# A change to a kernel

A Trainium2 kernel in Tile. Each change is traced through the code before it is run; then its result is given, and at the end why.

## The inputs

From the reference program:

~~~python
D_MODEL = 1024
BATCH = 1
SEQ = 512
DEPTH = 2
CHUNK = 64
HEAD_DIM = 64
QBLOCK = 128
ROPE_THETA = 10000.0
EPS = 1e-6
NEG = -1e30
A_HEADS = 8
IDX_HEADS = 4
IDX_DIM = 64
IDX_TOPK_MAX = 256
B_HEADS = 8
B_PAST_CHUNKS = 8
B_REL_CLIP = 256
C_HEADS = 8
D_HEADS = 8
D_KV_HEADS = 2
D_GROUP = D_HEADS // D_KV_HEADS
D_WINDOW = 128
D_WINDOW_CHUNKS = -(-D_WINDOW // CHUNK)
D_FF = 2816
CONV_WIDTH = 3
N_EVEN = (DEPTH + 1) // 2
N_ODD = DEPTH // 2
EVEN_SPLITS = (A_HEADS * HEAD_DIM, A_HEADS * HEAD_DIM, A_HEADS * HEAD_DIM,
               IDX_HEADS * IDX_DIM, IDX_DIM, IDX_HEADS,
               B_HEADS * HEAD_DIM, B_HEADS * HEAD_DIM, B_HEADS * HEAD_DIM)
ODD_SPLITS = (C_HEADS * HEAD_DIM, C_HEADS * HEAD_DIM, C_HEADS * HEAD_DIM, C_HEADS,
              D_HEADS * HEAD_DIM, D_KV_HEADS * HEAD_DIM, D_KV_HEADS * HEAD_DIM)
EVEN_IN = sum(EVEN_SPLITS)
ODD_IN = sum(ODD_SPLITS)
EVEN_OUT = (A_HEADS + B_HEADS) * HEAD_DIM
_drawn_inputs = setup_inputs
def setup_inputs(seed: int = 0) -> dict:
    key = jax.random.key(seed)
    ks = jax.random.split(key, 17)
    f32 = jnp.float32
    nrm = lambda k, shape, s: jax.random.normal(k, shape, f32) * s
    return {
        'x': nrm(ks[0], (BATCH, SEQ, D_MODEL), 1.0),
        'norm_mix_g': 1.0 + nrm(ks[1], (DEPTH, D_MODEL), 0.1),
        'norm_ffn_g': 1.0 + nrm(ks[2], (DEPTH, D_MODEL), 0.1),
        'norm_out_g': 1.0 + nrm(ks[3], (D_MODEL,), 0.1),
        'even_w_in': nrm(ks[4], (N_EVEN, D_MODEL, EVEN_IN), D_MODEL ** -0.5),
        'even_w_out': nrm(ks[5], (N_EVEN, EVEN_OUT, D_MODEL), EVEN_OUT ** -0.5),
        'idx_k_ln_g': 1.0 + nrm(ks[6], (N_EVEN, IDX_DIM), 0.1),
        'idx_k_ln_b': nrm(ks[7], (N_EVEN, IDX_DIM), 0.02),
        'rel_bias': nrm(ks[8], (N_EVEN, B_HEADS, 2 * B_REL_CLIP + 1), 0.5),
        'odd_w_in': nrm(ks[9], (N_ODD, D_MODEL, ODD_IN), D_MODEL ** -0.5),
        'odd_w_out': nrm(ks[10], (N_ODD, ODD_OUT, D_MODEL), ODD_OUT ** -0.5),
        'forget_b': jax.random.uniform(ks[11], (N_ODD, C_HEADS), f32, 1.0, 5.0),
        'sinks': nrm(ks[12], (N_ODD, D_HEADS), 1.0),
        'ffn_w_up': nrm(ks[13], (DEPTH, D_MODEL, 2 * D_FF), D_MODEL ** -0.5),
        'ffn_conv_w': nrm(ks[14], (DEPTH, CONV_WIDTH, 2 * D_FF), CONV_WIDTH ** -0.5),
        'ffn_conv_b': nrm(ks[15], (DEPTH, 2 * D_FF), 0.02),
        'ffn_w_down': nrm(ks[16], (DEPTH, D_FF, D_MODEL), D_FF ** -0.5),
    }
def setup_inputs(seed=0):
    import zlib
    import numpy as np
    out = dict(_drawn_inputs(seed))
    spreads = {}
    factors = {'idx_k_ln_b': 4.264, 'sinks': 8.0}
    for name, (base, spread) in spreads.items():
        noise = np.random.default_rng([zlib.crc32(name.encode()), seed]).standard_normal(out[name].shape)
        drawn = base * np.exp(spread * noise) if base else spread * noise
        out[name] = jnp.asarray(drawn.astype(out[name].dtype))
    for name, factor in factors.items():
        out[name] = (out[name] * factor).astype(out[name].dtype)
    return out
~~~

## The kernel

This version passes the check below. Parts that the changes do not touch are left out, as marked.

~~~python
from contextlib import ExitStack
import numpy as np
import concourse.bass as bass
import concourse.tile as tile
from concourse import mybir
from concourse.masks import make_identity
from concourse._compat import with_exitstack
F32 = mybir.dt.float32
F32R = mybir.dt.float32r
AF = mybir.ActivationFunctionType
OP = mybir.AluOpType
PSUM = bass.MemoryType.PSUM
D = 1024
SEQ = 512
NT = SEQ // 128
KD = D // 128
HD = 64
# ... lines 18 to 20 left out
BIG = 1e30
TOPK = 128
NC_FF = 2 * NFF
def stream_plan():
    plan = []
    for g in range(4):
        plan.append(("i", g))
    for g in range(4):
        plan.append(("vB", g))
    for p in range(4):
        plan.append(("qB", p))
        plan.append(("kB", p))
    for nm in ("A1", "vA", "A2"):
        for g in range(4):
            plan.append((nm, g))
    for half in ("oB", "oA"):
        for n in range(2):
            for g in range(2):
                plan.append((half, n, g))
    plan += ffn_plan(0)
    for g in range(4):
        plan.append(("d", g))
    for g in range(4):
        plan.append(("vC", g))
    for p in range(4):
        plan.append(("qC", p))
        plan.append(("kC", p))
    for g in range(4):
        plan.append(("qD", g))
    for half in ("oC", "oD"):
        for n in range(2):
            for g in range(2):
                plan.append((half, n, g))
    plan += ffn_plan(1)
    return plan
def ffn_plan(layer):
    plan = []
    for j in range(NFF):
        plan.append(("g", layer, j))
        plan.append(("u", layer, j))
    for n in range(2):
        for g in range(NFF // 2):
            plan.append(("w", layer, n, g))
    return plan
PLAN = stream_plan()
WIDE = [k for k in PLAN if k[0] not in ("i", "d")]
WIDE_AT = {k: i for i, k in enumerate(WIDE)}
NI = 324
ND = 264
@with_exitstack
def trunk(ctx, tc, a, out):
    nc = tc.nc
    cp = ctx.enter_context(tc.tile_pool(name="const", bufs=1))
    hp = ctx.enter_context(tc.tile_pool(name="resid", bufs=1))
    xp = ctx.enter_context(tc.tile_pool(name="xt", bufs=1))
    wp = ctx.enter_context(tc.tile_pool(name="wts", bufs=4))
    sp = ctx.enter_context(tc.tile_pool(name="scr", bufs=2))
    smp = ctx.enter_context(tc.tile_pool(name="small", bufs=8))
    acc = ctx.enter_context(tc.tile_pool(name="acc", bufs=4, space=PSUM))
    ps2 = ctx.enter_context(tc.tile_pool(name="ps2", bufs=2, space=PSUM))
    def bank(tag, shape=(128, 512)):
        pool = acc if tag == "acc" else ps2
        return pool.tile(list(shape), F32, name=tag, tag=tag)
    h = [hp.tile([128, D], F32, name=f"h{t}") for t in range(NT)]
    for t in range(NT):
        nc.sync.dma_start(h[t], a["x"][t * 128:(t + 1) * 128, :])
    ident = cp.tile([128, 128], F32, name="ident")
# ... lines 88 to 96 stand in the diff
            self.ready = {}
        def issue(self):
            key = PLAN[self.pos]
            self.pos += 1
            if key[0] == "i":
                src, w = a["w_i"][key[1]], 2 * NI
            elif key[0] == "d":
                src, w = a["w_d"][key[1]], 2 * ND
            else:
                src, w = a["w"][WIDE_AT[key]], 1024
            raw = wp.tile([128, 1024], F32, name="raw", tag="raw", bufs=2)
            nc.sync.dma_start(raw[:, :w], src)
            hi = wp.tile([128, 1024], F32R, name="whi", tag="whi")
# ... lines 110 to 112 left out
            self.ready[key] = (hi, lo)
        def ahead(self, n):
            while len(self.ready) < n and self.pos < len(PLAN):
                self.issue()
        def get(self, key, ncol):
            while key not in self.ready:
                self.issue()
            hi, lo = self.ready.pop(key)
# ... lines 121 to 126 stand in the diff
        nc.tensor.matmul(o, ll, rh, start=False, stop=stop)
    xT = [xp.tile([128, KD, SEQ], F32R, name=f"xT{i}") for i in range(2)]
    def hilo(dh, dl, src):
        nc.scalar.activation(dh, src, AF.Copy)
        nc.vector.tensor_tensor(dl, src, dh.bitcast(F32), OP.subtract)
    def load_gain(i):
        g = cp.tile([128, D], F32, name="gain", tag="gain")
        nc.sync.dma_start(g, a["gains"][i:i + 1, :].partition_broadcast(128))
        return g
    epsc = cp.tile([128, 1], F32, name="epsc")
    nc.vector.memset(epsc, EPS)
    def inv_root(dst, v):
        nc.scalar.activation(dst, v, AF.Sqrt, bias=epsc)
        nc.vector.reciprocal(dst, dst)
    def normed(t, g):
        xn = sp.tile([128, D], F32, name="scr", tag="scr")
        ms = smp.tile([128, 1], F32, name="ms", tag="s1")
        nc.scalar.activation(xn, h[t], AF.Square, scale=1.0 / 32.0, accum_out=ms)
        rs = smp.tile([128, 1], F32, name="rs", tag="s1")
# ... lines 146 to 165 stand in the diff
        def piece(t):
            if t == 0:
                hold["w"] = [W.get((name, g), ncol) for g in range(4)]
            tok_piece(hold["w"], t, ncol, evac)
        return [lambda t=t: piece(t) for t in range(NT)]
    def chan_tile(key):
        W.ahead(2)
        wh, wl = W.get(key, 128)
# ... lines 174 to 179 stand in the diff
        t1, t2 = tmp[:, 0, :nh], tmp[:, 1, :nh]
        c = ropeC[:, t, which, :]
        s = ropeS[:, t, which, :]
        if len(c.shape) == 2:
            c = c[:, None, :].to_broadcast([128, nh, HD])
            s = s[:, None, :].to_broadcast([128, nh, HD])
            nc.vector.tensor_tensor(t1, src, c, OP.mult)
            nc.vector.tensor_tensor(t2[:, :, 0:32], src[:, :, 32:64], s[:, :, 0:32], OP.mult)
            nc.vector.tensor_tensor(t2[:, :, 32:64], src[:, :, 0:32], s[:, :, 32:64], OP.mult)
        else:
            n2 = nh // 2
            c = c[:, :, None, :].to_broadcast([128, 2, n2, HD])
            s = s[:, :, None, :].to_broadcast([128, 2, n2, HD])
# ... lines 193 to 195 left out
            nc.vector.tensor_tensor(v1, sv, c, OP.mult)
            nc.vector.tensor_tensor(v2[:, :, :, 0:32], sv[:, :, :, 32:64], s[:, :, :, 0:32], OP.mult)
            nc.vector.tensor_tensor(v2[:, :, :, 32:64], sv[:, :, :, 0:32], s[:, :, :, 32:64], OP.mult)
        for d in (dst if isinstance(dst, list) else [dst]):
            nc.gpsimd.tensor_tensor(d, t1, t2, OP.add)
    def add_resid(t, n, o):
        hs = h[t][:, n * 512:(n + 1) * 512]
# ... lines 203 to 228 stand in the diff
        Ls = [P[:, 64 * i * (i + 1):64 * (i + 1) * (i + 2)] for i in range(NT)]
        for i in range(NT):
            w = 128 * (i + 1)
            s = bank("s")[:, :w]
            q0, q1 = [qk[r0:r0 + 64, b, 0, i * 128:w] for b in range(2)]
            k0, k1 = [qk[r0:r0 + 64, b, 1, 0:w] for b in range(2)]
            mm3(s, q0, q1, k0, k1, True, True)
            L = Ls[i]
            nc.vector.tensor_tensor_reduce(out=L, in0=s, in1=bias[i], scale=1.0, scalar=3e38,
                                           op0=OP.add, op1=OP.min, accum_out=nm[:, i:i + 1])
            nc.scalar.activation(L, L, AF.Exp, scale=-1.0, bias=nm[:, i:i + 1],
                                 accum_out=sm[:, i:i + 1])
        rs = smp.tile([128, NT], F32, name="rs4", tag="s4")
        nc.vector.reciprocal(rs, sm)
# ... lines 243 to 252 stand in the diff
                where[j] = off
                for i in range(j, NT):
                    nc.tensor.transpose(pt[:, off:off + 128], Ls[i][:, j * 128:(j + 1) * 128], ident)
                    off += 128
            th = mp.tile([128, 512], F32R, name="PTh", tag="PTh", bufs=3)
            tl = mp.tile([128, 512], F32R, name="PTl", tag="PTl", bufs=3)
# ... lines 259 to 271 stand in the diff
        Y = job["pair"]["Y"]
        r = slice(64 * e, 64 * e + 64)
        nc.scalar.activation(Y[r], o[64 * (1 - e):64 * (1 - e) + 64], AF.Copy)
        nc.vector.tensor_tensor(Y[r], o[r], Y[r], OP.add)
        if e == 1:
            y = job["pair"]["y"] = mp.tile([128, 2, 512], F32R, name="yT", tag="yT", bufs=5 if ybufs == 2 else 4)
            hilo(y[:, 0], y[:, 1], Y)
    def evac_v(VS, nh):
        def f(t, o):
            ov = o.rearrange("p (h d) -> p h d", h=nh)
            hilo(VS[:, t, :, 0, :], VS[:, t, :, 1, :], ov)
        return f
    def chan_pair(mp, qkey, kkey, store):
        def q():
            qk = mp.tile([128, 2, 2, SEQ], F32R, name="qk", tag="qk", bufs=3)
            store["qk"] = qk
            o = chan_tile(qkey)
            nc.scalar.activation(qk[:, 0, 0], o, AF.Copy, scale=-0.125)
            nc.vector.scalar_tensor_tensor(qk[:, 1, 0], o, -0.125, qk[:, 0, 0].bitcast(F32),
                                           op0=OP.mult, op1=OP.subtract)
        def k():
            qk = store["qk"]
            o = chan_tile(kkey)
            hilo(qk[:, 0, 1], qk[:, 1, 1], o)
        return [q, k]
    gain = load_gain(0)
    W.ahead(1)
# ... lines 299 to 309 stand in the diff
            raw = mp.tile([128, 5, HD], F32, name="ir", tag="Y", bufs=2)
            nc.scalar.activation(raw[:, 0:4].rearrange("p a d -> p (a d)"), o[:, 0:256], AF.Copy)
            nc.vector.tensor_copy(wi[:, t, :], o[:, 320:324])
            st6 = smp.tile([128, 6], F32, name="st6", tag="s6")
            mv = smp.tile([128, 2], F32, name="mv", tag="s2")
            nc.vector.bn_stats(st6, o[:, 256:320])
            nc.vector.bn_aggr(mv, st6)
            rstd = smp.tile([128, 1], F32, name="rstd", tag="s1")
            inv_root(rstd, mv[:, 1:2])
            kk = raw[:, 4]
# ... lines 320 to 336 stand in the diff
        work = {}
        def idx_scores(i):
            w = 128 * (i + 1)
            wk = mp.tile([128, w], F32, name=f"wk{i}", tag=f"wk{i}")
            work[i] = wk
            tmp = mp.tile([128, 2, 512], F32, name="P", tag="P", bufs=2)
            for hh in range(4):
                r0 = 64 * (hh % 2)
                s = bank("s")[:, :w]
                mm3(s, iq[r0:r0 + 64, 0, hh // 2, i * 128:w], iq[r0:r0 + 64, 1, hh // 2, i * 128:w],
                    ik[r0:r0 + 64, 0, 0, 0:w], ik[r0:r0 + 64, 1, 0, 0:w], True, True)
                rl = tmp[:, hh % 2, :w]
                nc.scalar.activation(rl, s, AF.Relu)
                if hh == 0:
                    nc.vector.tensor_scalar(wk, rl, wi[:, i, 0:1], 0.0, op0=OP.mult, op1=OP.add)
                else:
                    nc.vector.scalar_tensor_tensor(wk, rl, wi[:, i, hh:hh + 1], wk, op0=OP.mult, op1=OP.add)
            nc.gpsimd.memset(wk[0:64, w - 64:w], -BIG)
        def topk(i):
# ... lines 356 to 360 left out
            nc.vector.tensor_scalar(wk, wk, -2e38, BIG, op0=OP.is_gt, op1=OP.mult)
            nc.gpsimd.memset(wk[0:64, 128 * i + 64:128 * i + 128], BIG)
        def bias_b(hh):
            def f():
                T = mp.tile([128, 512], F32, name="T", tag="T", bufs=2)
                nc.gpsimd.dma_start(T, a["relb"][hh])
                nc.gpsimd.tensor_scalar(T, T, -1.0, 1.0, op0=OP.mult, op1=OP.mult)
                nc.gpsimd.memset(T[0:64, 448:512], BIG)
                return [T[:, 384 - 128 * i:512] for i in range(NT)]
            return f
        pairs = [{} for _ in range(8)]
        VA = {}
        qkA = {}
        def evac_vA(t, o):
            if t == 0:
                VA["t"] = mp.tile([128, NT, 8, 2, HD], F32R, name="VS", tag="VS", bufs=1)
            evac_v(VA["t"], 8)(t, o)
        def evac_A(half):
            def f(t, o):
# ... lines 380 to 395 stand in the diff
        for i in range(1, NT):
            idx_scores(i)
        fills = []
        for p in range(1, 4):
            fills += chan_pair(mp, ("qB", p), ("kB", p), pairs[p])
        fills += tok_group("A1", 512, evac_A(0))
        fill_b = [fills[n:n + 1] for n in range(6)] + [fills[6:8], fills[8:10]]
        fv = tok_group("vA", 512, evac_vA)
        f2 = tok_group("A2", 512, evac_A(1))
        fill_a = [fv, f2[:2], f2[2:3], f2[3:]]
        items = [("B", hh, fill_b[hh]) for hh in range(8)] + \
                [("A", hh, fill_a[hh] if hh < 4 else []) for hh in range(8)]
# ... lines 408 to 439 stand in the diff
            fp = st.enter_context(tc.tile_pool(name=f"ffn{layer}", bufs=1))
            cw = fp.tile([128, NC_FF, 4], F32, name="cw")
            nc.gpsimd.dma_start(cw, a["conv"][layer])
            act = [fp.tile([128, 2, SEQ], F32R, name=f"act{j}") for j in range(NFF)]
            def conv(o, c, dst):
                nc.scalar.activation(dst, o, AF.Identity, scale=cw[:, c, 2:3], bias=cw[:, c, 3:4])
                nc.vector.scalar_tensor_tensor(dst[:, 1:], o[:, :SEQ - 1], cw[:, c, 1:2], dst[:, 1:],
# ... lines 447 to 458 stand in the diff
            for n in range(2):
                os_ = [bank("acc") for t in range(NT)]
                tail = NFF // 2 - (3 if n == 1 else 0)
                for g in range(tail):
                    W.ahead(2)
                    wh, wl = W.get(("w", layer, n, g), 512)
                    for t in range(NT):
                        for k in range(2):
                            kk = 2 * g + k
                            mm3(os_[t], act[kk][:, 0, t * 128:(t + 1) * 128], act[kk][:, 1, t * 128:(t + 1) * 128],
                                wh[:, k, :], wl[:, k, :], kk == 0, kk == NFF - 1)
                rest = [W.get(("w", layer, n, g), 512) for g in range(tail, NFF // 2)]
                for t in range(NT):
                    for g in range(tail, NFF // 2):
                        wh, wl = rest[g - tail]
                        for k in range(2):
# ... lines 475 to 480 stand in the diff
    gain2 = {}
# ... lines 482 to 488 stand in the diff
        fb = cp.tile([128, 8], F32, name="fb")
        nc.gpsimd.dma_start(fb, a["forget_b"].partition_broadcast(128))
        nsink = cp.tile([128, 8], F32, name="nsink")
        sink = cp.tile([128, 8], F32, name="sink")
        nc.gpsimd.dma_start(sink, a["sinks"].partition_broadcast(128))
        nc.vector.tensor_scalar(nsink, sink, -1.0, None, op0=OP.mult)
        dmask = mp.tile([128, 256], F32, name="dmask")
        nc.vector.memset(dmask, 0.0)
        nc.vector.memset(dmask[0:64, 192:256], BIG)
        nc.vector.memset(dmask[64:128, 0:64], BIG)
        tri = mp.tile([128, SEQ], F32R, name="tri", tag="yT", bufs=4)
        trif = mp.tile([128, SEQ], F32, name="trif", tag="Y")
        nc.gpsimd.memset(trif, 1.0)
        nc.gpsimd.affine_select(out=trif, in_=trif, pattern=[[1, SEQ]], compare_op=OP.is_ge, fill=0.0,
                                base=0, channel_multiplier=-1)
        nc.vector.tensor_copy(tri, trif)
        kdT = mp.tile([128, 2, SEQ], F32R, name="kdT")
        VD = mp.tile([128, NT, 2, 2, HD], F32R, name="VD")
        zf = cp.tile([128, NT, 8], F32, name="zf")
# ... lines 508 to 518 stand in the diff
        lf = cp.tile([128, NT, 8], F32, name="lf")
        nc.vector.tensor_scalar(e1, zf, -1.0, None, op0=OP.mult)
        nc.vector.tensor_tensor(e1, e1, zf, OP.min)
        nc.scalar.activation(e1, e1, AF.Exp)
        nc.scalar.activation(e1, e1, AF.Ln, bias=1.0)
        nc.vector.tensor_scalar(lf, zf, 0.0, None, op0=OP.min)
        nc.vector.tensor_tensor(lf, lf, e1, OP.subtract)
        lfh = cp.tile([128, 2, NT, 8], F32R, name="lfh")
        nc.vector.tensor_copy(lfh[:, 0], lf)
        nc.vector.tensor_tensor(lfh[:, 1], lf, lfh[:, 0].bitcast(F32), OP.subtract)
# ... lines 529 to 534 stand in the diff
                nc.tensor.matmul(pf[:, j * 128:], lfh[:, b, j, :], tri[:, :512 - 128 * j],
                                 start=(j == 0 and b == 0), stop=(j == NT - 1 and b == 1))
        FT = mp.tile([8, SEQ], F32, name="FT", tag="Y")
        FTh = mp.tile([40, SEQ], F32R, name="FTh")
        nc.vector.memset(FTh.bitcast(F32), 0.0)
# ... lines 540 to 552 stand in the diff
            def f():
                sel = mp.tile([40, 128], F32R, name="sel", tag="sel", bufs=2)
                nc.vector.tensor_tensor(sel, ident[:40, hh:hh + 1].to_broadcast([40, 128]),
                                        ident[:40, 32 + hh:33 + hh].to_broadcast([40, 128]), OP.add)
                pb = bank("tp")
                nc.tensor.matmul(pb, sel, FTh, start=True, stop=True)
                gs = []
                Gt = mp.tile([128, 1280], F32, name="G", tag="G")
                for i in range(NT):
                    w = 128 * (i + 1)
                    G = Gt[:, 64 * i * (i + 1):64 * (i + 1) * (i + 2)]
                    nc.scalar.activation(G, pb[:, :w], AF.Identity, bias=nF[:, i, hh:hh + 1])
                    dg = G[:, i * 128:w]
                    nc.gpsimd.affine_select(out=dg, in_=dg, pattern=[[-1, 128]], compare_op=OP.is_ge,
                                            fill=BIG, base=0, channel_multiplier=1)
                    gs.append(G)
                return gs
            return f
        for f in chan_pair(mp, ("qC", 0), ("kC", 0), pairs[0]):
            f()
        fills = []
        for p in range(1, 4):
            fills += chan_pair(mp, ("qC", p), ("kC", p), pairs[p])
        qd = {}
        def evac_qd(t, o):
# ... lines 578 to 605 stand in the diff
            k0 = (i - 1) * 128 if i else 0
            r0 = 64 * g
            nm = smp.tile([128, 4], F32, name="nm", tag="s4")
            sm = smp.tile([128, 4], F32, name="sm", tag="s4")
            P = mp.tile([128, 4, 256], F32, name="P", tag="P", bufs=2)
            Ls = [P[:, 0:2], P[:, 2:4]]
            for hh in range(2):
                s = bank("s", (128, 2, 256))
                L = Ls[hh]
                for e in range(2):
                    j = 2 * hh + e
                    qt = qd[hh]
                    mm3(s[:, e, :nk], qt[r0:r0 + 64, 0, e, i * 128:(i + 1) * 128],
                        qt[r0:r0 + 64, 1, e, i * 128:(i + 1) * 128],
                        kdT[r0:r0 + 64, 0, k0:k0 + nk], kdT[r0:r0 + 64, 1, k0:k0 + nk], True, True)
                for e in range(2):
                    j = 2 * hh + e
# ... lines 623 to 625 left out
                    nc.scalar.activation(L[:, e, :nk], L[:, e, :nk], AF.Exp, scale=-1.0, bias=nm[:, j:j + 1],
                                         accum_out=sm[:, j:j + 1])
            es = smp.tile([128, 4], F32, name="es", tag="s4")
            nc.vector.tensor_tensor(es, nm, sink[:, 4 * g:4 * g + 4], OP.add)
            nc.scalar.activation(es, es, AF.Exp)
            nc.vector.tensor_tensor(sm, sm, es, OP.add)
            rs = smp.tile([128, 4], F32, name="rs4", tag="s4")
            nc.vector.reciprocal(rs, sm)
            for j in range(4):
# ... lines 635 to 643 stand in the diff
                    nc.tensor.transpose(pt[:, j, :], Ls[j // 2][:, j % 2, n * 128:(n + 1) * 128], ident)
# ... lines 645 to 650 stand in the diff
            r = slice(64 * g, 64 * g + 64)
            nc.scalar.activation(Yd[r], o[64 * (1 - g):64 * (1 - g) + 64], AF.Copy)
            nc.vector.tensor_tensor(Yd[r], o[r], Yd[r], OP.add)
# ... lines 654 to 663 stand in the diff
        pend = None
# ... lines 665 to 678 stand in the diff
            gain2["g"] = load_gain(4)
        xn = normed(t, gain2["g"])
        nc.sync.dma_start(out[t * 128:(t + 1) * 128, :], xn)
    ffn(1, after1)
def _layout(inp):
    f = {k: np.ascontiguousarray(v) for k, v in inp.items()}
    w0, w1 = f["even_w_in"][0], f["odd_w_in"][0]
    wo0, wo1 = f["even_w_out"][0], f["odd_w_out"][0]
    up, dn = f["ffn_w_up"], f["ffn_w_down"]
    qa, ka, va, qi, ki, wi, qb, kb, vb = [int(v) for v in np.cumsum([0, 512, 512, 512, 256, 64, 4, 512, 512])]
    qc, kc, vc, fc, qd, kd, vd = [int(v) for v in np.cumsum([0, 512, 512, 512, 8, 512, 128])]
# ... lines 690 to 692 left out
    def chan(w, c0):
        return w[:, c0:c0 + 128].reshape(KD, 128, 128).transpose(1, 0, 2).reshape(128, 1024)
    def r(c0, n):
        return np.arange(c0, c0 + n)
    dperm = np.concatenate([r(64 * (4 * g + j), 64) for j in range(4) for g in range(2)])
    wo1d = wo1[512:][dperm]
    def one(key):
        nm = key[0]
        if nm == "vB":
            return tok(w0, key[1], r(vb, 512))
        if nm == "qB":
            return chan(w0, qb + 128 * key[1])
        if nm == "kB":
            return chan(w0, kb + 128 * key[1])
        if nm == "vA":
            return tok(w0, key[1], r(va, 512))
        if nm in ("A1", "A2"):
            o = 0 if nm == "A1" else 256
            return tok(w0, key[1], np.concatenate([r(qa + o, 256), r(ka + o, 256)]))
        if nm == "oB":
            return tok(wo0[512:], key[2], r(512 * key[1], 512))
        if nm == "oA":
            return tok(wo0[:512], key[2], r(512 * key[1], 512))
        if nm == "vC":
            return tok(w1, key[1], r(vc, 512))
        if nm == "qC":
            return chan(w1, qc + 128 * key[1])
        if nm == "kC":
            return chan(w1, kc + 128 * key[1])
        if nm == "qD":
            return tok(w1, key[1], qd + dperm)
        if nm == "oC":
            return tok(wo1[:512], key[2], r(512 * key[1], 512))
        if nm == "oD":
            return tok(wo1d, key[2], r(512 * key[1], 512))
        if nm == "g":
            return chan(up[key[1]], 128 * key[2])
        if nm == "u":
            return chan(up[key[1]], DFF + 128 * key[2])
        if nm == "w":
            return tok(dn[key[1]], key[3], r(512 * key[2], 512))
        raise KeyError(key)
# ... lines 735 to 739 left out
    arr["w_i"] = np.stack([tok(w0, g, r(qi, NI)) for g in range(4)])
# ... lines 741 to 749 left out
    inv = (np.float32(1.0) / np.power(np.float32(10000.0), np.arange(0, HD, 2, dtype=np.float32) / np.float32(HD)))
# ... lines 751 to 755 left out
    for nm, tab in (("ropeC", C), ("ropeS", S)):
        both = np.stack([tab * sc, tab], axis=1)
        arr[nm] = both.reshape(NT, 128, 2, HD).transpose(1, 0, 2, 3)
    return {k: np.ascontiguousarray(v, dtype=np.float32) for k, v in arr.items()}
def kernel(**inputs):
# ... lines 761 to 765 left out
    aps = {k: nc.dram_tensor(f"in_{k}", v.shape, mybir.dt.from_np(v.dtype), kind="ExternalInput").ap()
           for k, v in data.items()}
    out = nc.dram_tensor("out_y", (SEQ, D), F32, kind="ExternalOutput").ap()
# ... lines 769 to 772 left out
~~~

## The check

Each version is built for the chip and then run in the instruction-level simulator with its race detector on. The run must end, and the outputs must be finite and agree with the reference within bounds. A version can fail by a data race, a semaphore race, a deadlock, NaN or inf, wrong values, a read of memory that it has not written, or a refusal by the build. The simulator fills memory that was never written with NaN and refuses most reads of bytes that still belong to an earlier tile. Tile gives a tile its slot at its first write; tiles of one tag take their slots in the order in which the code first writes them, while other ready work may be reordered; a deadlock over slots is found when the kernel is built. The race detector takes semaphore waits and drains, with what follows from them, as order. Queue order serves between TensorE's matmuls and transposes, except in the row-tile case below; on another engine it does not order a compute instruction's write after an earlier compute instruction's read, whatever the distance. It also counts as data races, when nothing orders them, two engines on one PSUM bank and 32-partition quadrant, reads included; two matmuls from different row tiles of one tiling mode into one bank and quadrant; and two Pool instructions in which different Q7 cores both read or both write the same 16 partitions, the cores being counted from each operand's start partition. A wait on an engine's compute instruction covers its earlier compute instructions. Most reads of SBUF or PSUM bytes last written under another tensor's name are refused, padding included.

## Change 1, to the kernel above

~~~diff
--- before.py
+++ after.py
@@ -88,9 +88,6 @@
     make_identity(nc, ident)
     ropeC = cp.tile([128, NT, 2, HD], F32, name="ropeC")
     ropeS = cp.tile([128, NT, 2, HD], F32, name="ropeS")
-    cmask = cp.tile([128, 128], F32, name="cmask")
-    nc.vector.memset(cmask, 0.0)
-    nc.vector.memset(cmask[0:64, 64:128], BIG)
     class Stream:
         def __init__(self):
             self.pos = 0
@@ -121,6 +118,20 @@
             k = 1024 // ncol if ncol in (128, 512) else 2
             return [x[:, :k * ncol].rearrange("p (k c) -> p k c", k=k) for x in (hi, lo)]
     W = Stream()
+    class Later:
+        def __init__(self):
+            self.q = []
+        def push(self, n, fn):
+            self.q.append([n, fn])
+        def tick(self):
+            for e in self.q:
+                e[0] -= 1
+            while self.q and self.q[0][0] <= 0:
+                self.q.pop(0)[1]()
+        def drain(self):
+            while self.q:
+                self.q.pop(0)[1]()
+    later = Later()
     def mm3(o, lh, ll, rh, rl, start, stop):
         nc.tensor.matmul(o, lh, rh, start=start, stop=False)
         nc.tensor.matmul(o, lh, rl, start=False, stop=False)
@@ -146,20 +157,23 @@
         inv_root(rs, ms)
         nc.vector.scalar_tensor_tensor(xn, h[t], rs, g, op0=OP.mult, op1=OP.mult)
         return xn
-    def norm_tile(t, g):
+    def norm_tile(t, g, lag):
         xn = normed(t, g)
-        for q in range(2):
-            pt = bank("tp", (128, 4, 128))
-            for k in range(4):
-                nc.tensor.transpose(pt[:, k, :], xn[:, (4 * q + k) * 128:(4 * q + k + 1) * 128], ident)
-            hilo(xT[0][:, 4 * q:4 * q + 4, t * 128:(t + 1) * 128],
-                 xT[1][:, 4 * q:4 * q + 4, t * 128:(t + 1) * 128], pt)
+        def turn():
+            for q in range(2):
+                pt = bank("tp", (128, 4, 128))
+                for k in range(4):
+                    nc.tensor.transpose(pt[:, k, :], xn[:, (4 * q + k) * 128:(4 * q + k + 1) * 128], ident)
+                hilo(xT[0][:, 4 * q:4 * q + 4, t * 128:(t + 1) * 128],
+                     xT[1][:, 4 * q:4 * q + 4, t * 128:(t + 1) * 128], pt)
+        later.push(lag, turn)
     def tok_piece(ws, t, ncol, evac):
         o = bank("acc")
         for k in range(KD):
             wh, wl = ws[k // 2]
             mm3(o[:, :ncol], xT[0][:, k, t * 128:(t + 1) * 128], xT[1][:, k, t * 128:(t + 1) * 128],
                 wh[:, k % 2, :], wl[:, k % 2, :], k == 0, k == KD - 1)
+        later.tick()
         evac(t, o[:, :ncol])
     def tok_group(name, ncol, evac):
         hold = {}
@@ -174,6 +188,7 @@
         o = bank("acc")
         for k in range(KD):
             mm3(o, wh[:, k, :], wl[:, k, :], xT[0][:, k, :], xT[1][:, k, :], k == 0, k == KD - 1)
+        later.tick()
         return o
     def rope(src, t, which, dst, nh):
         tmp = sp.tile([128, 2, 8, HD], F32, name="scr", tag="scr")
@@ -203,26 +218,25 @@
         nc.vector.tensor_tensor(hs, o, hs, OP.add)
     def out_half(name, ys, after=None):
         hold = {}
-        def piece(t):
-            if t == 0:
-                hold["w"] = {(n, g): W.get((name, n, g), 512) for n in range(2) for g in range(2)}
-            for n in range(2):
-                o = bank("acc")
-                for k in range(4):
-                    wh, wl = hold["w"][(n, k // 2)]
-                    y = ys[k]
-                    mm3(o, y[:, 0, t * 128:(t + 1) * 128], y[:, 1, t * 128:(t + 1) * 128],
-                        wh[:, k % 2, :], wl[:, k % 2, :], k == 0, k == 3)
-                add_resid(t, n, o)
-            if after is not None:
+        def piece(t, n):
+            if t == 0 and n == 0:
+                hold["w"] = {(m, g): W.get((name, m, g), 512) for m in range(2) for g in range(2)}
+            o = bank("acc")
+            for k in range(4):
+                wh, wl = hold["w"][(n, k // 2)]
+                y = ys[k]
+                mm3(o, y[:, 0, t * 128:(t + 1) * 128], y[:, 1, t * 128:(t + 1) * 128],
+                    wh[:, k % 2, :], wl[:, k % 2, :], k == 0, k == 3)
+            later.tick()
+            add_resid(t, n, o)
+            if after is not None and n == 1:
                 after(t)
-        return [lambda t=t: piece(t) for t in range(NT)]
+        return [lambda t=t, n=n: piece(t, n) for t in range(NT) for n in range(2)]
     def load_rope():
         nc.sync.dma_start(ropeC, a["ropeC"])
         nc.sync.dma_start(ropeS, a["ropeS"])
     def a_scores(mp, job):
         qk, r0, bias = job["qk"], job["r0"], job["bias"]
-        bias = bias() if callable(bias) else bias
         nm = smp.tile([128, NT], F32, name="nm", tag="s4")
         sm = smp.tile([128, NT], F32, name="sm", tag="s4")
         P = mp.tile([128, 1280], F32, name="P", tag="P", bufs=2)
@@ -243,10 +257,9 @@
         for i in range(NT):
             nc.gpsimd.tensor_scalar(Ls[i], Ls[i], rs[:, i:i + 1], 1.0, op0=OP.mult, op1=OP.mult)
         return Ls
-    def a_finish(mp, job, Ls, ybufs=2):
-        packs = [[0], [1, 3], [2]]
+    def a_finish(mp, job, Ls, fills, ybufs=2):
         where = {}
-        for pk in packs:
+        def turn(pk):
             pt = bank("tp")
             off = 0
             for j in pk:
@@ -259,13 +272,19 @@
             hilo(th[:, :off], tl[:, :off], pt[:, :off])
             for j in pk:
                 where[j] = (th, tl, where[j])
+        turn([0])
+        turn([1, 3])
+        for f in fills:
+            f()
+        turn([2])
         o = bank("acc")
-        for j in range(NT):
+        order = [0, 1, 3, 2]
+        for j in order:
             th, tl, off = where[j]
             n = 512 - 128 * j
             v = job["V"][:, j].rearrange("p a d -> p (a d)")
             nc.tensor.matmul(o[:, j * 128:512], v, th[:, off:off + n], start=j == 0, stop=False)
-            nc.tensor.matmul(o[:, j * 128:512], v, tl[:, off:off + n], start=False, stop=j == NT - 1)
+            nc.tensor.matmul(o[:, j * 128:512], v, tl[:, off:off + n], start=False, stop=j == order[-1])
         e = job["e"]
         if e == 0:
             job["pair"]["Y"] = mp.tile([128, 512], F32, name="Y", tag="Y", bufs=ybufs)
@@ -299,11 +318,12 @@
     load_rope()
     with ExitStack() as st:
         mp = st.enter_context(tc.tile_pool(name="mix0", bufs=1))
-        lng = cp.tile([128, 2, HD], F32, name="lng")
+        cmask = mp.tile([128, 128], F32, name="cmask")
+        nc.vector.memset(cmask, 0.0)
+        nc.vector.memset(cmask[0:64, 64:128], BIG)
+        lng = mp.tile([128, 2, HD], F32, name="lng")
         nc.sync.dma_start(lng, a["idx_ln"].partition_broadcast(128))
         wi = cp.tile([128, NT, 4], F32, name="wi")
-        for t in range(NT):
-            norm_tile(t, gain)
         iq = mp.tile([128, 2, 2, SEQ], F32R, name="qk", tag="qk", bufs=3)
         ik = mp.tile([128, 2, 2, SEQ], F32R, name="qk", tag="qk", bufs=3)
         def evac_idx(t, o):
@@ -320,17 +340,24 @@
             nc.vector.tensor_scalar(kk, o[:, 256:320], mv[:, 0:1], rstd, op0=OP.subtract, op1=OP.mult)
             nc.vector.tensor_tensor(kk, kk, lng[:, 0], OP.mult)
             nc.vector.tensor_tensor(kk, kk, lng[:, 1], OP.add)
-            qr = sp.tile([128, 6, HD], F32, name="scr2", tag="scr2", bufs=1)
+            qr = sp.tile([128, 6, HD], F32, name="scr2", tag="scr2", bufs=2)
             rope(raw, t, 1, qr[:, 0:5], 5)
             nc.gpsimd.tensor_copy(qr[:, 5], qr[:, 4])
-            pt = bank("tp", (128, 4, 128))
-            for b in range(3):
-                nc.tensor.transpose(pt[:, b, :], qr[:, 2 * b:2 * b + 2].rearrange("p a d -> p (a d)"), ident)
-            ts_ = slice(t * 128, (t + 1) * 128)
-            hilo(iq[:, 0, :, ts_], iq[:, 1, :, ts_], pt[:, 0:2])
-            hilo(ik[:, 0, 0, ts_], ik[:, 1, 0, ts_], pt[:, 2])
-        for f in tok_group("i", NI, evac_idx):
-            f()
+            def turn():
+                pt = bank("tp", (128, 4, 128))
+                for b in range(3):
+                    nc.tensor.transpose(pt[:, b, :], qr[:, 2 * b:2 * b + 2].rearrange("p a d -> p (a d)"), ident)
+                ts_ = slice(t * 128, (t + 1) * 128)
+                hilo(iq[:, 0, :, ts_], iq[:, 1, :, ts_], pt[:, 0:2])
+                hilo(ik[:, 0, 0, ts_], ik[:, 1, 0, ts_], pt[:, 2])
+            later.push(2, turn)
+        norm_tile(0, gain, 0)
+        later.tick()
+        fi = tok_group("i", NI, evac_idx)
+        for t in range(NT):
+            if t < NT - 1:
+                norm_tile(t + 1, gain, 1)
+            fi[t]()
         VB = mp.tile([128, NT, 8, 2, HD], F32R, name="VS", tag="VS", bufs=1)
         for f in tok_group("vB", 512, evac_v(VB, 8)):
             f()
@@ -380,16 +407,18 @@
                 if t == 0:
                     for p in range(2):
                         qkA[2 * half + p] = mp.tile([128, 2, 2, SEQ], F32R, name="qk", tag="qk", bufs=3)
-                qr = sp.tile([128, 8, HD], F32, name="scr2", tag="scr2", bufs=1)
+                qr = sp.tile([128, 8, HD], F32, name="scr2", tag="scr2", bufs=2)
                 rope(o.rearrange("p (a d) -> p a d", a=8), t, slice(0, 2), qr, 8)
-                pt = bank("tp", (128, 2, 2, 128))
-                for b in range(4):
-                    nc.tensor.transpose(pt[:, b // 2, b % 2, :],
-                                        qr[:, 2 * b:2 * b + 2].rearrange("p a d -> p (a d)"), ident)
-                for p in range(2):
-                    qk = qkA[2 * half + p]
-                    ts_ = slice(t * 128, (t + 1) * 128)
-                    hilo(qk[:, 0, :, ts_], qk[:, 1, :, ts_], pt[:, :, p, :])
+                def turn():
+                    pt = bank("tp", (128, 2, 2, 128))
+                    for b in range(4):
+                        nc.tensor.transpose(pt[:, b // 2, b % 2, :],
+                                            qr[:, 2 * b:2 * b + 2].rearrange("p a d -> p (a d)"), ident)
+                    for p in range(2):
+                        qk = qkA[2 * half + p]
+                        ts_ = slice(t * 128, (t + 1) * 128)
+                        hilo(qk[:, 0, :, ts_], qk[:, 1, :, ts_], pt[:, :, p, :])
+                later.push(1, turn)
             return f
         for f in chan_pair(mp, ("qB", 0), ("kB", 0), pairs[0]):
             f()
@@ -408,32 +437,38 @@
         def finish_pair_list(lo_):
             return [pairs[lo_ + p]["y"] for p in range(4)]
         pend = None
+        nb = {0: bias_b(0)()}
         for kind, hh, fs in items:
             p = hh // 2
             if kind == "B":
                 job = dict(qk=pairs[p]["qk"], r0=64 * (hh % 2), e=hh % 2, pair=pairs[p],
-                           V=VB[:, :, hh], bias=bias_b(hh))
+                           V=VB[:, :, hh], bias=nb.pop(hh))
+                if hh < 7:
+                    nb[hh + 1] = bias_b(hh + 1)()
             else:
                 if hh == 0:
+                    later.drain()
                     for i in (1, 2, 3):
                         topk(i)
                 if hh == 4:
+                    later.drain()
                     oB = out_half("oB", finish_pair_list(0))
                 if hh >= 4:
-                    fs = [oB[hh - 4]]
+                    fs = oB[2 * (hh - 4):2 * (hh - 4) + 2]
                 job = dict(qk=qkA[p], r0=64 * (hh % 2), e=hh % 2, pair=pairs[4 + p],
                            bias=[cmask, work[1], work[2], work[3]])
             Ls = a_scores(mp, job)
             if pend is not None:
-                a_finish(mp, *pend)
-            for f in fs:
-                f()
+                a_finish(mp, *pend, fs)
+            else:
+                for f in fs:
+                    f()
             if kind == "A":
                 job["V"] = VA["t"][:, :, hh]
             pend = (job, Ls)
-        a_finish(mp, *pend)
+        a_finish(mp, *pend, [])
         gain = load_gain(1)
-        for f in out_half("oA", finish_pair_list(4), after=lambda t: norm_tile(t, gain)):
+        for f in out_half("oA", finish_pair_list(4), after=lambda t: norm_tile(t, gain, 2)):
             f()
     def ffn(layer, after):
         with ExitStack() as st:
@@ -447,12 +482,30 @@
                                                op0=OP.mult, op1=OP.add)
                 nc.vector.scalar_tensor_tensor(dst[:, 2:], o[:, :SEQ - 2], cw[:, c, 0:1], dst[:, 2:],
                                                op0=OP.mult, op1=OP.add)
+            def part(ws, o, c0, c1):
+                wh, wl = ws
+                for k in range(KD):
+                    mm3(o[:, c0:c1], wh[:, k, :], wl[:, k, :], xT[0][:, k, c0:c1], xT[1][:, k, c0:c1],
+                        k == 0, k == KD - 1)
+            early = {}
+            for key in (("g", layer, 0), ("u", layer, 0), ("g", layer, 1)):
+                ws = W.get(key, 128)
+                o = bank("acc")
+                part(ws, o, 0, 256)
+                early[key] = (ws, o)
+            later.drain()
+            def up(key):
+                if key in early:
+                    ws, o = early.pop(key)
+                    part(ws, o, 256, 512)
+                    return o
+                return chan_tile(key)
             for j in range(NFF):
                 tmp = sp.tile([128, 2, SEQ], F32, name="scr", tag="scr")
-                g = chan_tile(("g", layer, j))
+                g = up(("g", layer, j))
                 conv(g, j, tmp[:, 0])
                 nc.scalar.activation(tmp[:, 0], tmp[:, 0], AF.Silu)
-                u = chan_tile(("u", layer, j))
+                u = up(("u", layer, j))
                 conv(u, NFF + j, tmp[:, 1])
                 nc.vector.tensor_tensor(tmp[:, 0], tmp[:, 0], tmp[:, 1], OP.mult)
                 hilo(act[j][:, 0], act[j][:, 1], tmp[:, 0])
@@ -475,6 +528,7 @@
                             kk = 2 * g + k
                             mm3(os_[t], act[kk][:, 0, t * 128:(t + 1) * 128], act[kk][:, 1, t * 128:(t + 1) * 128],
                                 wh[:, k, :], wl[:, k, :], kk == 0, kk == NFF - 1)
+                    later.tick()
                     add_resid(t, n, os_[t])
                     if n == 1:
                         after(t)
@@ -482,7 +536,7 @@
     def after0(t):
         if t == 0:
             gain2["g"] = load_gain(2)
-        norm_tile(t, gain2["g"])
+        norm_tile(t, gain2["g"], 1 if t < 3 else 2)
     ffn(0, after0)
     with ExitStack() as st:
         mp = st.enter_context(tc.tile_pool(name="mix1", bufs=1))
@@ -508,11 +562,13 @@
         def evac_d(t, o):
             hilo(VD[:, t, :, 0, :], VD[:, t, :, 1, :], o[:, 128:256].rearrange("p (a d) -> p a d", a=2))
             nc.vector.tensor_tensor(zf[:, t, :], o[:, 256:264], fb, OP.add)
-            qr = sp.tile([128, 2, HD], F32, name="scr2", tag="scr2", bufs=1)
+            qr = sp.tile([128, 2, HD], F32, name="scr2", tag="scr2", bufs=2)
             rope(o[:, 0:128].rearrange("p (a d) -> p a d", a=2), t, 1, qr, 2)
-            pt = bank("tp", (128, 128))
-            nc.tensor.transpose(pt, qr.rearrange("p a d -> p (a d)"), ident)
-            hilo(kdT[:, 0, t * 128:(t + 1) * 128], kdT[:, 1, t * 128:(t + 1) * 128], pt)
+            def turn():
+                pt = bank("tp", (128, 128))
+                nc.tensor.transpose(pt, qr.rearrange("p a d -> p (a d)"), ident)
+                hilo(kdT[:, 0, t * 128:(t + 1) * 128], kdT[:, 1, t * 128:(t + 1) * 128], pt)
+            later.push(2, turn)
         for f in tok_group("d", ND, evac_d):
             f()
         e1 = cp.tile([128, NT, 8], F32, name="e1")
@@ -529,6 +585,7 @@
         VC = mp.tile([128, NT, 8, 2, HD], F32R, name="VS", tag="VS", bufs=1)
         vC = tok_group("vC", 512, evac_v(VC, 8))
         vC[0]()
+        vC[1]()
         pf = bank("acc")[:8, :]
         for j in range(NT):
             for b in range(2):
@@ -540,13 +597,12 @@
         nc.vector.tensor_copy(FT, pf)
         nc.vector.tensor_copy(FTh[0:8], FT)
         nc.vector.tensor_tensor(FTh[32:40], FT, FTh[0:8].bitcast(F32), OP.subtract)
-        vC[1]()
+        vC[2]()
         nF = cp.tile([128, NT, 8], F32, name="nF")
         pt = bank("tp", (128, NT, 8))
         for t in range(NT):
             nc.tensor.transpose(pt[:, t, :], FT[:, t * 128:(t + 1) * 128], ident[:8, :8])
         nc.vector.tensor_scalar(nF, pt, -1.0, None, op0=OP.mult)
-        vC[2]()
         vC[3]()
         pairs = [{} for _ in range(4)]
         def bias_c(hh):
@@ -578,28 +634,35 @@
             if t == 0:
                 for g in range(2):
                     qd[g] = mp.tile([128, 2, 2, SEQ], F32R, name="qk", tag="qk", bufs=3)
-            qr = sp.tile([128, 8, HD], F32, name="scr2", tag="scr2", bufs=1)
+            qr = sp.tile([128, 8, HD], F32, name="scr2", tag="scr2", bufs=2)
             rope(o.rearrange("p (a d) -> p a d", a=8), t, 0, qr, 8)
-            pt = bank("tp", (128, 4, 128))
-            for b in range(4):
-                nc.tensor.transpose(pt[:, b, :], qr[:, 2 * b:2 * b + 2].rearrange("p a d -> p (a d)"), ident)
-            ts_ = slice(t * 128, (t + 1) * 128)
-            for g in range(2):
-                hilo(qd[g][:, 0, :, ts_], qd[g][:, 1, :, ts_], pt[:, 2 * g:2 * g + 2, :])
+            def turn():
+                pt = bank("tp", (128, 4, 128))
+                for b in range(4):
+                    nc.tensor.transpose(pt[:, b, :], qr[:, 2 * b:2 * b + 2].rearrange("p a d -> p (a d)"), ident)
+                ts_ = slice(t * 128, (t + 1) * 128)
+                for g in range(2):
+                    hilo(qd[g][:, 0, :, ts_], qd[g][:, 1, :, ts_], pt[:, 2 * g:2 * g + 2, :])
+            later.push(1, turn)
         fills += tok_group("qD", 512, evac_qd)
         fill_c = [fills[n:n + 1] for n in range(6)] + [fills[6:8], fills[8:10]]
         pend = None
+        nb = {0: bias_c(0)()}
         for hh in range(8):
             p = hh // 2
             job = dict(qk=pairs[p]["qk"], r0=64 * (hh % 2), e=hh % 2, pair=pairs[p],
-                       V=VC[:, :, hh], bias=bias_c(hh))
+                       V=VC[:, :, hh], bias=nb.pop(hh))
             Ls = a_scores(mp, job)
+            if hh < 7:
+                nb[hh + 1] = bias_c(hh + 1)()
             if pend is not None:
-                a_finish(mp, *pend, ybufs=1)
-            for f in fill_c[hh]:
-                f()
+                a_finish(mp, *pend, fill_c[hh], ybufs=1)
+            else:
+                for f in fill_c[hh]:
+                    f()
             pend = (job, Ls)
-        a_finish(mp, *pend, ybufs=1)
+        a_finish(mp, *pend, [], ybufs=1)
+        later.drain()
         oC = out_half("oC", [pairs[p]["y"] for p in range(4)])
         def d_scores(i, g):
             nk = 256 if i else 128
@@ -635,9 +698,9 @@
                 l = Ls[j // 2][:, j % 2, :nk]
                 nc.gpsimd.tensor_scalar(l, l, rs[:, j:j + 1], 1.0, op0=OP.mult, op1=OP.mult)
             return Ls
-        def d_finish(i, g, Ls, Yd):
+        def d_finish(i, g, Ls, Yd, fills):
             blocks = [i - 1, i] if i else [0]
-            o = bank("acc", (128, 4, 128))
+            pts = []
             for n, b in enumerate(blocks):
                 pt = bank("tp", (128, 4, 128))
                 for j in range(4):
@@ -645,6 +708,12 @@
                 th = mp.tile([128, 4, 128], F32R, name="PTh", tag="PTh", bufs=3)
                 tl = mp.tile([128, 4, 128], F32R, name="PTl", tag="PTl", bufs=3)
                 hilo(th, tl, pt)
+                pts.append((th, tl))
+            for f in fills:
+                f()
+            o = bank("acc", (128, 4, 128))
+            for n, b in enumerate(blocks):
+                th, tl = pts[n]
                 v = VD[:, b, g].rearrange("p a d -> p (a d)")
                 nc.tensor.matmul(o, v, th, start=n == 0, stop=False)
                 nc.tensor.matmul(o, v, tl, start=False, stop=n == len(blocks) - 1)
@@ -654,10 +723,10 @@
         ydt = mp.tile([128, 4, 2, SEQ], F32R, name="VS", tag="VS", bufs=1)
         yd = [ydt[:, j] for j in range(4)]
         Yds = {}
-        def d_end(i, g, Ls):
+        def d_end(i, g, Ls, fills):
             if g == 0:
                 Yds[i] = mp.tile([128, 4, 128], F32, name="Y", tag="Y")
-            d_finish(i, g, Ls, Yds[i])
+            d_finish(i, g, Ls, Yds[i], fills)
             if g == 1:
                 for j in range(4):
                     hilo(yd[j][:, 0, i * 128:(i + 1) * 128], yd[j][:, 1, i * 128:(i + 1) * 128], Yds[i][:, j])
@@ -665,14 +734,14 @@
         units = [(i, g) for i in range(NT) for g in range(2)]
         for n, (i, g) in enumerate(units):
             Ls = d_scores(i, g)
-            if n < 4:
+            if pend is not None:
+                d_end(*pend, [oC[n]])
+            else:
                 oC[n]()
-            if pend is not None:
-                d_end(*pend)
             pend = (i, g, Ls)
-        d_end(*pend)
+        d_end(*pend, [])
         gain = load_gain(3)
-        for f in out_half("oD", yd, after=lambda t: norm_tile(t, gain)):
+        for f in out_half("oD", yd, after=lambda t: norm_tile(t, gain, 2)):
             f()
     def after1(t):
         if t == 0:
~~~

### Trace

1. Diff inventory, in order.
- `cmask` leaves the `const` pool and reappears in `mix0`; `lng` moves from `cp` to `mp`.
- `Later` is new: `push(n, fn)`, `tick()`, `drain()`. It is a FIFO list at trace time.
- `norm_tile(t, g, lag)` defers its transposes and the `hilo` into `xT`. `xn` (tag `scr`, 2 slots) stays live.
- `tok_piece`, `chan_tile`, `out_half` pieces and the ffn tail now call `later.tick()` after their matmuls.
- `out_half` gives 8 pieces (t, n) in place of 4.
- `a_scores` takes a ready bias.
- `a_finish` takes `fills`, run after `turn([0])` and `turn([1, 3])` and before `turn([2])` and the PV matmuls. The j order is 0, 1, 3, 2.
- `scr2` goes to 2 slots; `evac_idx`, `evac_A`, `evac_d` and `evac_qd` defer their transposes.
- The first norm tiles are interleaved with the `i` group.
- Biases are made one head ahead (`T`, 2 slots; `G`, 1 slot).
- ffn: three early half-bank groups, then `later.drain()`.
- `vC` pieces move earlier. `d_finish` and `d_end` take fills; `oC` is spread over 8 units.

2. `out_half` with lag 2. `norm_tile(t)` is pushed after piece (t,1). Ticks at (t+1,0) and (t+1,1) bring it to 0, and its turn is traced before `norm_tile(t+1)`. One `xn` is outstanding against two `scr` slots. After piece (3,1) only tile 3 is pending.

3. Early ffn groups. They read `xT[..., 0:256]`, tiles 0 and 1, both turned by step 2. Does `start` on the 256:512 half spoil 0:256? The Trainium skill's PSUM page says that `first_mm` clears bits over the bank, not data. The first half closed with `k == KD - 1` and nothing accumulates onto it again, so its values stand. The three groups take 3 of the 4 `acc` banks. `later.drain()` precedes the reads of 256:512.

4. Weight slots (`whi`, 4). Early gets hold g0, u0 and g1. At u1, `W.ahead(2)` issues u1 and g2; g2 needs g0's slot, whose last matmuls were traced in `up(("g", layer, 0))`. That closes it. `oC` holds four weights over 8 units and no other `W.get` falls between.

5. Bias one ahead. `T` for hh+1 is written before `a_scores(hh)` and takes the slot of hh-1, whose reads are already traced. `G`, one slot, is written after `a_scores(hh)` has read the old one. Both hold.

6. First use of the queue, run by hand. `norm_tile(0, gain, 0)` and one tick: norm0 runs.
- t=0: push norm1 with 1. `fi[0]` reads tile 0, ticks, norm1 runs; `evac_idx` pushes idx0 with 2. Queue: [idx0:2].
- t=1: push norm2 with 1. `fi[1]` reads tile 1 and ticks: idx0:1, norm2:0.

Does norm2 run? The loop is `while self.q and self.q[0][0] <= 0`; the head is idx0 at 1, so nothing pops. Then idx1:2 is pushed.
- t=2: push norm3:1. `fi[2]` calls `tok_piece`, whose `mm3` reads `xT[0][:, k, 256:384]` before `later.tick()`.

norm2's `hilo` has not been traced. No earlier line writes those columns of `xT`, so these matmuls read memory never written, which the simulator holds as NaN. This is a certain fault at run time, if the build completes.

7. Slots for `scr` in the same stretch: xn2 is pending, the rope tmp of t=1 is finished, xn3 takes that slot. The tick of `fi[2]` turns idx0 to 0 and norm2 to -1 and pops both. idx1 is at 1 and blocks norm3, so xn3 alone stays live and rope's tmp has a slot. `scr2` at that point has qr0 released by its turn and qr1 live, so qr2 fits. No slot cycle arises here, but at `fi[3]` tile 3 is likewise read before norm3's turn.

8. `a_finish` with fills, at the change from B to A. Slots of tag `VS`: `VB = mp.tile(..., tag="VS", bufs=1)` and `VA["t"] = mp.tile(..., tag="VS", bufs=1)`. One slot serves both.
- Item A, hh=0: `fs` is `fill_a[0]`, which is `fv`, the four `vA` pieces. `pend` is B's hh=7, with `V=VB[:, :, hh]`.
- The call is `a_finish(mp, *pend, fs)`. Inside: `turn([0])`, `turn([1, 3])`, then `for f in fills: f()`, then `turn([2])`, `o = bank("acc")` and the matmuls with `v = job["V"][:, j]`, which read `VB`.

Before the change the fills came after the whole of `a_finish`, so the last `VB` read preceded the first `VA` write. Now it follows.

9. Can the scheduler reorder around that? The first write of `VA` is the `hilo` of `vA` piece 0, and it needs `VB` released. That needs the PV matmuls of B7. Their `o` is an `acc` tile, and tiles of a tag get slots in code order. `acc` has 4 banks and the four tiles ahead of `o` are those of `vA` pieces 0 to 3.
- Each of those four banks is freed only when its `evac_vA` has read it into `VA`.
- All four evacuations need the `VS` slot.
- `o` is the fifth `acc` tile and needs one of the four banks.

So: `VA` waits for `VB`'s release, that for the PV matmuls, those for an `acc` bank, and that for an evacuation into `VA`. The cycle has no exit on any schedule, because earlier `acc` tiles do not help: the four live ones fill the pool.

10. Could another place free it? `turn([2])` uses `tp`, a separate tag, so it frees no `acc` bank. `later.tick()` in the `vA` pieces finds an empty queue after `later.drain()` at hh=0. `VB` gets no second slot. The cycle stands.

11. Remaining places. In mix1, `ydt` shares `VS` with `VC`; its first write is in `d_end`, after the last `a_finish`, so no cycle. The `qk` tag (3 slots): pair tiles are written inside fills, and PV matmuls do not read `qk`, so the later PV position adds no holder. In `d_finish` one `oC` piece takes one `acc` bank and frees it through `add_resid`. The new j order 0, 1, 3, 2 keeps `start` on j=0 over the full width, and `stop` falls on j=2.

12. Weighing. Two faults are certain. The read of unwritten `xT` columns (step 6) shows only when the program runs. The slot cycle over `VS` and `acc` (steps 8, 9) is found when the kernel is built, so it is met first. The forecast is a deadlock at build.

Verdict before the run: it deadlocks (chance of passing: 2 in 100).

### Result

The version deadlocked.

~~~text
DeadlockException: Deadlock detected!
Tile gain_5421 (needed by I-5422, InstDMACopy from kernel.py::145) is waiting for a slot of tag 'gain' (without tag= or offset=, a tile's tag is its name) of pool 'const' (bufs=1); all of that tag's slots are held by gain_2874.
Tile VS_1912 (needed by I-1913, InstActivation from kernel.py::141) is waiting for a slot of tag 'VS' (without tag= or offset=, a tile's tag is its name) of pool 'mix0' (bufs=1); all of that tag's slots are held by VS_417.
Tile acc_2003 (needed by I-2004, InstMatmult from kernel.py::286) is waiting for a slot of tag 'acc' (without tag= or offset=, a tile's tag is its name) of pool 'acc' (bufs=4); all of that tag's slots are held by acc_1887, acc_1915, acc_1942, acc_1969.
Tile s_2199 (needed by I-2200, InstMatmult from kernel.py::136) is waiting for a slot of tag 's' (without tag= or offset=, a tile's tag is its name) of pool 'ps2' (bufs=2); all of that tag's slots are held by s_2187, s_2193.
Tile PTh_2055 (needed by I-2057, InstActivation from kernel.py::141) is waiting for a slot of tag 'PTh' (without tag= or offset=, a tile's tag is its name) of pool 'mix0' (bufs=3); all of that tag's slots are held by PTh_1850, PTh_1859, PTh_1999.
Tile P_2186 (needed by I-2191, InstCustomDveAnt from kernel.py::251) is waiting for a slot of tag 'P' (without tag= or offset=, a tile's tag is its name) of pool 'mix0' (bufs=2); all of that tag's slots are held by P_1814, P_2019.
Tile whi_2468 (needed by I-2470, InstActivation from kernel.py::108) is waiting for a slot of tag 'whi' (without tag= or offset=, a tile's tag is its name) of pool 'wts' (bufs=4); all of that tag's slots are held by whi_2070, whi_2076, whi_2082, whi_2088.
Tile raw_2478 (needed by I-2479, InstDMACopy from kernel.py::105) is waiting for a slot of tag 'raw' (without tag= or offset=, a tile's tag is its name) of pool 'wts' (bufs=2); all of that tag's slots are held by raw_2466, raw_2472.
[cut]
~~~

## Trying a fix

Steps 8 and 9 found this: VS_1912 is `VA`, VS_417 is `VB`, acc_2003 is the PV `o`; the four acc holders are the `vA` pieces. The message is cut. Item A0 must finish B7 before `fv`. Step 6's blocked norm turns also need curing, in `tick`.

~~~diff
--- before.py
+++ after.py
@@ -127,6 +127,8 @@
             for e in self.q:
                 e[0] -= 1
-            while self.q and self.q[0][0] <= 0:
-                self.q.pop(0)[1]()
+            due = [e for e in self.q if e[0] <= 0]
+            self.q = [e for e in self.q if e[0] > 0]
+            for e in due:
+                e[1]()
         def drain(self):
             while self.q:
@@ -459,4 +461,7 @@
                            bias=[cmask, work[1], work[2], work[3]])
             Ls = a_scores(mp, job)
+            if kind == "A" and hh == 0:
+                a_finish(mp, *pend, [])
+                pend = None
             if pend is not None:
                 a_finish(mp, *pend, fs)
~~~

B7's matmuls now take their `acc` bank and finish with `VB` before any `vA` piece, so the slot cycle is gone. Due turns no longer wait behind `idx0`: norm2 runs at `fi[1]`, norm3 at `fi[2]`, each before its tile is read. `scr` and `scr2` still need at most two slots. No tile is added; the `mix1` space total is close to full, and a hidden race in the moved turns is the remaining risk. Chance of passing: 85 in 100.

The patched version passed the check.

The run confirms that the patched version builds and computes right values; it was not run on a chip. Both hunks passed together, so neither is proven alone. The patch is a cure: `VB` is read before `VA` is written, and due turns no longer wait behind `idx0`. Given up is the overlap of the four `vA` pieces with B7's `a_finish`, as before the change. A lag of 1 in `evac_idx` would also have released norm2 and norm3.

## Why change 1 failed

The deciding rule comes from the check's slot rule and the message: a tile needs a free slot at its first write, and tiles of one tag are first written in code order. Before the change, the fills followed the whole `a_finish`, so the last `VB` read came before the first `VA` write.

The second fault's rule: a read must be traced after the write that it needs. `norm_tile` used to write `xT` at once, with no queue between.

The trace in hindsight. The forecast was right. Steps 8 and 9 decided it and hold.

The result does not settle step 6. The `xT` read ahead of norm2's turn was not run, since no program was built. Recounted, it holds, and so does what step 7 says of norm3. The patched version lacks this fault: its `due` list runs every entry at or below 0 whatever the head holds, so norm2's turn is traced before the matmuls of `fi[2]`.

To carry over. When work is moved ahead of a consumer, list the tags it writes and check whether the consumer still reads an old tile whose slot the new tile needs; with one slot that is any old tile. Then count whether the moved pieces, while they wait for that slot, hold every slot of another tag that the consumer needs, as the four `acc` banks here.
